# A change to a kernel

A Trainium2 kernel in raw Bass. Each change is traced through the code before it is run; then its result is given, and at the end why.

## The inputs

From the reference program:

~~~python
D_MODEL = 1024
BATCH = 1
SEQ = 256
DEPTH = 2
GRID_W = 64
CTX_LEN = 256
N_MIXERS = 3
D_FF = 4 * D_MODEL
DEEPNORM_ALPHA = (2 * DEPTH) ** 0.25
DEEPNORM_BETA = (8 * DEPTH) ** -0.25
LN_EPS = 1e-5
RMS_EPS = 1e-6
GLA_HEADS = 4
GLA_DK = D_MODEL // 2
GLA_DV = D_MODEL
GLA_HK = GLA_DK // GLA_HEADS
GLA_HV = GLA_DV // GLA_HEADS
GLA_RANK = 16
GLA_GATE_NORM = 16.0
GLA_CHUNK = 64
GLA_IN = 2 * GLA_DK + 2 * GLA_DV + 2 * GLA_RANK
SSD_DI = 2 * D_MODEL
SSD_HEADDIM = 64
SSD_HEADS = SSD_DI // SSD_HEADDIM
SSD_GROUPS = 8
SSD_REP = SSD_HEADS // SSD_GROUPS
SSD_STATE = 128
SSD_CONV = 5
SSD_CHUNK = 64
SSD_GN = SSD_GROUPS * SSD_STATE
SSD_CONV_DIM = SSD_DI + 2 * SSD_GN
SSD_IN = SSD_DI + SSD_CONV_DIM + 2 * SSD_HEADS
HY_ORDER = 2
HY_SHORT = 3
HY_EMB = 33
HY_FW = 64
HY_DECAY_TARGET = 1e-2
HY_FAST_DECAY = 0.3
HY_SLOW_DECAY = 1.5
HY_FILTER_GAIN = 0.05
HEAD_DIM = 64
N_SLOTS = D_MODEL // HEAD_DIM
CONV_CH = D_MODEL // 2
CONV_W = 3
NA_HEADS = N_SLOTS // 2
NA_ROWS = 8
def setup_inputs(seed=0):
    out = dict(first_inputs(seed))
    for name, value in second_inputs(seed + 1).items():
        if name != "x":
            out[name + "_2"] = value
    return out
def setup_inputs(seed=0):
    import zlib
    import numpy as np
    out = dict(_drawn_inputs(seed))
    spreads = {}
    factors = {'gla_b_a2': 3.145,
     'gla_norm': 6.79,
     'ssd_conv_b': 6.527,
     'ssd_d': 5.824,
     'ssd_norm': 6.71,
     'ev_q_g_2': 8.0,
     'ev_k_g_2': 8.0,
     'ev_rpb_2': 8.0,
     'od_cq_g_2': 8.0,
     'od_ck_g_2': 8.0,
     'od_sink_2': 8.0,
     'od_dq_g_2': 8.0,
     'od_dk_g_2': 8.0,
     'od_lam_q2_2': 8.0,
     'od_lam_k2_2': 8.0,
     'od_subln_g_2': 4.792}
    for name, (base, spread) in spreads.items():
        noise = np.random.default_rng([zlib.crc32(name.encode()), seed]).standard_normal(out[name].shape)
        drawn = base * np.exp(spread * noise) if base else spread * noise
        out[name] = jnp.asarray(drawn.astype(out[name].dtype))
    for name, factor in factors.items():
        out[name] = (out[name] * factor).astype(out[name].dtype)
    return out
~~~

## The kernel

This version passes the check below. Parts that the changes do not touch are left out, as marked.

~~~python
from contextlib import ExitStack
import itertools
import math
import numpy as np
import concourse.bass as bass
from concourse import mybir
F32 = mybir.dt.float32
ALU = mybir.AluOpType
ACT = mybir.ActivationFunctionType
AX = mybir.AxisListType
P = 128
EXP_LN = "natural_log_exp_and_others"
D = 1024
KD = D // P
LAT = 256
CTX = 256
TOK = LAT + CTX
ROWS, GRID = 4, 64
# ... lines 19 to 21 left out
SLOTS = 4
SLOT = 4096
NEG = -1e30
ARENA = 23936
C_ID, C_TRIF, C_TRIB, C_ONE, C_HALF, C_COL, C_FLIP, C_IOTA, C_RANK, C_CAP = 0, 128, 256, 384, 512, 640, 704, 832, 960, 968
C_KEPT = 976
C_ROT, C_DUP, C_SWA, C_COS, C_SIN, C_END = 976, 1104, 1360, 1872, 2128, 2384
# ... lines 29 to 65 left out
class Signal:
    def __init__(self, sem):
        self.sem, self.made, self.seen = sem, 0, {}
    def given(self):
        self.made += 1
        return self.sem, 1
    def taken(self, who, n=1):
        self.seen[who] = self.seen.get(who, 0) + n
        return self.sem, self.seen[who]
    def passed(self, who, n=1):
        self.seen[who] = self.seen.get(who, 0) + n
class Chain:
    def __init__(self, eng, sem):
        self.eng, self.sem, self.n = eng, sem, 0
# ... lines 80 to 83 left out
    def wait(self, n=None):
        self.eng.wait_ge(self.sem, self.n if n is None else n)
class Banks:
    def __init__(self, banks, full, free):
        self.banks, self.full_sem, self.free_sem, self.base = banks, full, free, 0
        self.count = len(free)
    def __getitem__(self, i):
        return self.banks[(self.base + i) % self.count]
    def empty(self, pe, i):
        g = self.base + i
        if g >= self.count:
            pe.wait_ge(self.free_sem[g % self.count], g // self.count)
        return self.banks[g % self.count]
    def full(self, eng, i):
        eng.wait_ge(self.full_sem, self.base + i + 1)
        return self.banks[(self.base + i) % self.count]
    def freed(self, eng, i):
        g = self.base + i
        eng.wait_ge(self.free_sem[g % self.count], g // self.count + 1)
    def release(self, eng, i):
        eng.drain().then_inc(*self.free(i))
    def free(self, i):
        return self.free_sem[(self.base + i) % self.count], 1
class Weights:
# ... lines 108 to 114 stand in the diff
        self.dmas[n % SLOTS] += len(pieces)
        pe.wait_ge(self.landed[n % SLOTS], 16 * self.dmas[n % SLOTS])
        return self.view(n)
    def arrived(self, eng, n):
        count = sum(len(self.plan[m][0]) for m in range(n % SLOTS, n + 1, SLOTS))
        eng.wait_ge(self.landed[n % SLOTS], 16 * count)
        return self.view(n)
    def view(self, n):
        pieces, kt = self.plan[n]
        cols = sum(p.shape[-1] for p in pieces)
# ... lines 125 to 130 stand in the diff
        def sb(name, shape):
            return ctx.enter_context(nc.sbuf_tensor(name, shape, F32))
        def sem(name):
            return ctx.enter_context(nc.semaphore(name))
# ... lines 135 to 141 stand in the diff
        rstd_pair = sb("rstd", [P, 2, TOK])
        rstds = [rstd_pair[:, i, :] for i in range(2)]
        eps_cols = sb("eps", [P, 2])
        eps_col = {LN_EPS / ALPHA ** 2: eps_cols[:, 0:1], RMS_EPS: eps_cols[:, 1:2]}
        small = sb("small", [P, 64])
# ... lines 147 to 149 left out
        ident = const[:, C_ID:C_ID + P]
        tri = [const[:, C_TRIF:C_TRIF + P], const[:, C_TRIB:C_TRIB + P]]
        one = const[:, C_ONE:C_ONE + P]
        half = const[:, C_HALF:C_HALF + P]
        full_sem = sem("products")
# ... lines 155 to 160 stand in the diff
            return signals[name]
        ENG = ("pe", "act", "dve")
# ... lines 163 to 190 left out
        for nm in ("ev_q_g_2", "ev_k_g_2", "od_cq_g_2", "od_ck_g_2", "od_dq_g_2", "od_dk_g_2"):
            rowvec(nm, ("twice", I[nm]), 1)
        NR = sum(r[1] for r in rows)
        NT = -(-NR // P)
# ... lines 195 to 197 left out
        def arena_at(off, *dims):
            n = int(np.prod(dims))
            assert off + n <= ARENA, (off, dims)
            v = arena[:, off:off + n]
            if len(dims) == 2:
                v = v.rearrange("p (a b) -> p a b", a=dims[0])
            if len(dims) == 3:
                v = v.rearrange("p (a b c) -> p a b c", a=dims[0], b=dims[1])
            return v
        def bc(ap, n):
            return ap.unsqueeze(2).broadcast_to([ap.shape[0], ap.shape[1], n])
        def bcm(ap, n):
            return ap.unsqueeze(1).broadcast_to([ap.shape[0], n, ap.shape[1]])
        SEQ = {"lat": (0, LAT), "ctx": (LAT, TOK)}
        class Stage:
            products = 0
            guest = None
            joined = False
# ... lines 216 to 224 left out
        def dve_link(ch, ins):
            n = ch(ins)
            ch.wait(n)
# ... lines 228 to 237 left out
        halves = sb("halves", [P, 2, TOK])
# ... lines 239 to 244 left out
        def ada_column(blk, layer, f0, f1, ns):
            m = mods[2 * blk + layer]
            b0 = col[f"ada_b{blk}"] + 48 * layer
            src = ada_cols_bank[:, :].rearrange("p (a b) -> p a b", b=32)
            return dict(out=m[:, f0:f1, 0:ns], in0=src[:, f0:f1, 0:ns], in1=bc(VT[:, b0 + f0:b0 + f1], ns), op=ALU.add)
        def ada_finish(dve, ch, blk, layer, quarters, ns):
            m = mods[2 * blk + layer]
            for q in quarters:
                part = m[:, 8 * q:8 * q + 8, 0:ns]
# ... lines 254 to 260 left out
        class Start(Stage):
            products = 1 + KD + NT
            X, ROWS = 1, 1 + KD
            BLOCKS = 4
            def act(self, act, B, ch):
# ... lines 266 to 279 left out
                def load(dst, src):
                    act.dma_start(dst, src).then_inc(loads.sem, 16)
# ... lines 282 to 307 left out
            def conditions(self, sync):
                cond = S("cond_loads")
                for b, s in enumerate(("", "_2")):
                    for j, nm in enumerate(("c", "c_ctx")):
                        at = 16 * b + 8 * j
                        sync.dma_start(cond_rows[at:at + KD, :], r128(I[nm + s])).then_inc(cond.sem, 16)
                sync.dma_start(const[:, C_ID:C_ID + P], I["const"][:, C_ID:C_ID + P]).then_inc(cond.sem, 16)
# ... lines 315 to 378 left out
        rows_landed, rows_copied, guest_summed = sem("guest_rows_landed"), sem("guest_rows_copied"), sem("guest_summed")
# ... lines 380 to 523 left out
            def __init__(self, ln, m, q, T, snake, rms=False):
                self.ln, self.m, self.q, self.T, self.snake, self.rms = ln, m, q, T, snake, rms
                self.sides = 2 if T == TOK and not rms else 1
                self.products = 1 if ln is None else 2 + rms
                self.at, self.acc, self.sq = KD, n_acc, rl
# ... lines 529 to 661 left out
                    act.wait_ge(S("u_lat").sem, S("u_lat").made)
# ... lines 663 to 682 left out
        def feature_major(pe, B, i, w, c0, x, kt, t0, t1, m=P, ready=None):
# ... lines 684 to 703 left out
        def token_major(pe, B, i, w, c0, c1, x, kt, t):
            bank = B.empty(pe, i)
            for k in range(kt):
                ins = pe.matmul(bank[:, 0:c1 - c0], x[:, k, t * P:t * P + P], w[:, k, c0:c1], start=(k == 0),
                                stop=(k == kt - 1))
            ins.then_inc(full_sem, 1)
        class Residual(Stage):
            products = KD
            def __init__(self, w, x, kt, m, q, T, snake, norm=None, gated=False, ready=None):
                self.norm, self.gated = norm, gated
                self.ready = ready or (lambda pe, k: pe.wait_ge(*S("gated").taken("pe")))
                self.joined = gated or ready is not None
                self.products = KD + (norm.products if norm else 0)
                self.x, self.kt, self.m, self.q, self.T, self.snake = x, kt, m, q, T, snake
                self.per = min(4, SLOT // (kt * P))
                self.w = w
# ... lines 720 to 768 left out
            def __init__(self, v):
                u, n = v.shape[1] // 2, v.shape[2] // 2
                self.u, self.n = u, n
                self.c11, self.c12 = v[:, 0:u, 0:n], v[:, 0:u, n:2 * n]
                self.c21, self.c22 = v[:, u:2 * u, 0:n], v[:, u:2 * u, n:2 * n]
                self.second = v[:, u:2 * u, :].rearrange("p u (s t) -> p u s t", s=2)
# ... lines 775 to 903 left out
                dve.wait_ge(S("u_lat").sem, self.u_ready[0])
# ... lines 905 to 910 left out
            def __init__(self, w1, T, guest=None, ctx=False):
                self.guest, self.ctx, self.w1 = guest, ctx, w1
                self.lay(T, 32, 8, 32 * T)
                self.products = 56 + (KD if ctx else 0)
# ... lines 915 to 954 left out
            def __init__(self, w1, w3, T, guest=None):
                self.guest = guest
                nf = w1.shape[1] // P
                self.w = (w1, w3)
                self.quad = [(c, min(4, nf - c)) for c in range(0, nf, 4)]
                self.lay(T, nf, 2 * len(self.quad), nf * T + 4 * T)
                self.other = arena_at(nf * T, 4, T)
                self.products = len(self.order)
# ... lines 963 to 1110 left out
        def heads(v, off, n=P):
# ... lines 1112 to 1130 left out
            def __init__(self, guest):
                self.guest = guest
# ... lines 1133 to 1459 left out
        class Ssd(Stage):
            joined = True
            steps = [(0, 2), (1, 3), (0, 3), (1, 2), (0, 0), (1, 1), (0, 1), (1, 0)]
            Z_START, Z_TURN, Z_LAST = 2, (2, 2, 2, 2, 2, 2, 0, 2), 0
# ... lines 1464 to 1810 left out
        class EvenProject(Stage):
            joined = True
            FLIPS = [(raw, first, heads, c) for raw, first, heads in m_braw for c in range(0, heads * 384, 512)]
# ... lines 1814 to 2097 left out
        class OddProject(Stage):
# ... lines 2099 to 2132 left out
            def pe(self, pe, B):
                first = dict(cq=0, dq=512, ck=1024, dk=1280, dv=1792)
                for kind, j in self.order:
# ... lines 2136 to 2167 left out
                    elif kind == "lam":
                        pe.wait_ge(*S("lam").taken("pe"))
                        bank = B.empty(pe, i)
                        pe.matmul(bank[:, 0:2], one[0:64, :], small[0:64, 56:58], start=True, stop=True).then_inc(full_sem, 1)
                    if (kind, j) in (("cq", 3), ("dq", 3), ("cv", 3), ("dk", 3), ("dv", 3)):
                        W.used(full_sem, B.base + i + 1)
            def act(self, act, B, ch):
                act.dma_start(late, I["const"][:, C_KEPT:C_END]).then_inc(S("late_const").sem, 16)
                act.dma_start(sinks[:, 0:8], flat(I["od_sink_2"]).partition_broadcast(P)).then_inc(S("bias_loads").sem, 16)
                N = len(self.heads)
                for kind, j in self.order:
# ... lines 2179 to 2181 left out
                    if kind == "square":
                        x, _, T = self.head(j)
                        head_square(act, x, j, T)
                    if kind == "cv":
                        act.activation(m_v[:, j, 0:P], B.full(act, i)[:, 0:P], ACT.Copy).then_inc(*B.free(i))
                    if kind == "dv":
                        act.activation(m_v[:, j, P:P + 512], B.full(act, i)[:, :], ACT.Copy).then_inc(*B.free(i))
                    if kind == "lam":
                        act.activation(small[:, 58:60], B.full(act, i)[:, 0:2], ACT.Exp).then_inc(*B.free(i))
                rstd_drop(act, N)
            def dve(self, dve, B, ch):
# ... lines 2193 to 2195 left out
                dve.tensor_tensor(small[0:64, 57:58], lamv[0:64, 2:3], lamv[0:64, 3:4], ALU.mult).then_inc(*S("lam").given())
                dve.tensor_scalar(sub_gain, vc("subln"), 1.0 - LAM_INIT, None, ALU.mult)
                for kind, j in self.order:
                    i = self.index.get((kind, j))
                    if (kind, j) in self.heads:
                        x, _, T = self.head(self.heads.index((kind, j)))
# ... lines 2202 to 2206 left out
                    if kind == "turn":
                        x, _, T = self.head(j)
# ... lines 2209 to 2225 left out
                        dve.wait_ge(S("bias_loads").sem, 32)
                        dve.tensor_scalar(sinks[:, 8:16], sinks[:, 0:8], -1.0, None, ALU.mult)
# ... lines 2228 to 2311 stand in the diff
                dve.tensor_copy(overflow[:, :], small[0:1, 62:63]).then_inc(*S("overflow_known").given())
# ... lines 2313 to 2325 stand in the diff
                self.name, self.at, self.row, self.rows, self.grouped = name, at, row, rows, grouped
                self.shape = (rows, I[name].shape[3])
            def source(self, expert):
                w = I[self.name][0, bass.ds(expert, 1)].rearrange("e f d -> (e f) d")
                if self.grouped:
                    return w.rearrange("(g f) d -> f g d", g=GROUPS)[self.row:self.row + self.rows]
                return w[self.row:self.row + self.rows, :].rearrange("(k p) c -> p k c", p=P)
        class Experts(Stage):
            def __init__(self, n):
# ... lines 2335 to 2340 stand in the diff
                    if e == 0:
                        order += [("gather", 1, k) for k in range(KD)] + [("slots", 0, i) for i in range(4)]
                    else:
                        order += [("scatter", e - 1, i) for i in range(4)]
                    order += [(kind, e, i) for kind in ("turn", "output") for i in range(self.groups[e])]
                order += [("scatter", NE - 1, i) for i in range(4)]
                self.order = order
                self.index = {ev: i for i, ev in enumerate(order)}
                self.products = len(order)
            def slots(self, e):
                return slice(self.first[e], self.first[e + 1])
            def half(self, n):
                return slice(self.first[4 * n], self.first[4 * n + 4]), self.first[4 * n + 4] - self.first[4 * n]
            def gather_pe(self, pe, B, half_):
                pe.wait_ge(*S("gate_cols").taken("pe"))
                for k in range(KD):
                    i = self.index["gather", half_, k]
# ... lines 2358 to 2364 stand in the diff
                for i in range(4):
                    bank = B.empty(pe, self.index["slots", 0, i])
                    for j in range(2):
# ... lines 2368 to 2384 stand in the diff
                            for g in range(GROUPS):
                                c = m * FE + g * FG
                                ins = pe.matmul(bank[32 * g:32 * g + 32, 0:FG], x, w[:, 0, c:c + FG], start=(k == 0),
                                                stop=(k == KD - 1))
                            if k == KD - 1:
# ... lines 2390 to 2398 stand in the diff
                    bank = B.empty(pe, self.index["turn", e, s])
                    for j, (c, r) in enumerate(FCUTS):
                        ins = pe.transpose(bank[0:r, j * P:j * P + P], m_hid[:, s, c:c + r], ident)
                    ins.then_inc(B.full_sem, 1)
            def output_pe(self, pe, B, e):
                used = S("expert_rows")
                for s in range(self.groups[e]):
# ... lines 2406 to 2412 stand in the diff
                            for c in range(4):
                                ins = pe.matmul(banks[s][32 * c:32 * c + 32, 0:DG], m_turned_hid[0:r, j, s, 32 * g:32 * g + 32],
                                                w[0:r, g, c * DG:c * DG + DG], start=(j == g == 0),
                                                stop=(last and g == GROUPS - 1))
                            if last and g == GROUPS - 1:
# ... lines 2418 to 2426 stand in the diff
                for i in range(4):
                    bank = B.empty(pe, self.index["scatter", e, i])
                    for j in range(2):
                        f = 2 * i + j
                        ins = pe.matmul(bank[:, j * LAT:j * LAT + LAT], m_yt[e % 2][0:32 * self.groups[e], f * P:f * P + P],
                                        m_slot[0:32 * self.groups[e], e, :],
                                        start=True, stop=True)
# ... lines 2434 to 2446 stand in the diff
                        self.scatter_pe(pe, B, e - 1)
# ... lines 2448 to 2450 left out
            def gather_act(self, act, B, half_):
                at, n = self.half(half_)
# ... lines 2453 to 2459 stand in the diff
                    for s in range(self.groups[e]):
                        i = self.index["hidden", e, 2 * s]
                        if e and s < self.groups[e - 1]:
                            B.full(act, self.index["turn", e - 1, s])
                        bank = B.full(act, i)
                        act.activation(m_hid[:, s, :], bank[:, 0:FG], ACT.Silu).then_inc(*B.free(i))
                    if e == 0:
                        self.gather_act(act, B, 1)
                    if e:
                        B.full(act, self.index["output", e - 1, self.groups[e - 1] - 1])
                    for s in range(self.groups[e]):
                        i = self.index["turn", e, s]
# ... lines 2472 to 2484 left out
            def pick(self, dve, half_):
# ... lines 2486 to 2492 stand in the diff
                at, n = self.half(half_)
# ... lines 2494 to 2500 stand in the diff
                self.pick(dve, 0)
                self.pick(dve, 1)
                self.gather_dve(dve, B, 0)
# ... lines 2504 to 2513 stand in the diff
                        bank = B.full(dve, i)
                        B.freed(dve, i - 1)
                        dve.tensor_tensor(m_hid[:, s, :], bank[:, 0:FG], m_hid[:, s, :], ALU.mult).then_inc(*B.free(i))
                    if e == 0:
                        self.gather_dve(dve, B, 1)
                        for i in range(4):
                            at = self.index["slots", 0, i]
                            bank = B.full(dve, at)
                            for j in range(2):
                                e_, r = 2 * i + j, 32 * self.groups[2 * i + j]
                                ins = dve.tensor_copy(m_slot[0:r, e_, :], bank[0:r, j * LAT:j * LAT + LAT])
                            ins.then_inc(*B.free(at))
                    if e:
                        dve_link(ch, dve.drain())
                        for i in range(4):
                            at = self.index["scatter", e - 1, i]
# ... lines 2530 to 2536 left out
        class Store(Stage):
            products = 4
# ... lines 2539 to 2592 left out
        loop_at = len(stages) + 1
        stages += [Experts(n) for n in range(2)]
        if stop is not None:
            stages, loop_at = stages[:mark[stop]], None
# ... lines 2597 to 2600 left out
        block = ctx.enter_context(nc.Block())
        def part(name, st, eng, B, ch):
# ... lines 2603 to 2634 left out
        def _(pe):
            run("pe", pe, None)
        @block.scalar
        def _(act):
            run("act", act, Chain(act, chain_sem["act"]))
        @block.vector
        def _(dve):
            run("dve", dve, Chain(dve, chain_sem["dve"]))
        @block.gpsimd
        def _(pool):
            B, ch = Banks(banks_t, full_sem, free_sem), Chain(pool, chain_sem["pool"])
            barriers = 0
            for n, st in enumerate(stages):
                barriers += bool(n and not st.joined)
# ... lines 2649 to 2651 left out
                    st.pool(pool, B, ch)
# ... lines 2653 to 2685 stand in the diff
    import concourse.bacc as _bacc
# ... lines 2687 to 2704 left out
~~~

## The check

Each version is built for the chip and then run in the instruction-level simulator with its race detector on. The run must end, and the outputs must be finite and agree with the reference within bounds. A version can fail by a data race, a semaphore race, a deadlock, NaN or inf, wrong values, a read of memory that it has not written, or a refusal by the build. The simulator fills memory that was never written with NaN and refuses most reads of bytes that still belong to an earlier tile.

## Change 1, to the kernel above

~~~diff
--- before.py
+++ after.py
@@ -108,7 +108,6 @@
     def __init__(self, slots, landed):
         self.slots, self.landed, self.plan, self.done = slots, landed, [], []
         self.dmas = [0] * SLOTS
-        self.second_pass = None
     def block(self, pe, pieces, kt):
         n = len(self.plan)
         self.plan.append((pieces, kt))
@@ -125,6 +124,40 @@
         return self.slots[n % SLOTS][:, 0:kt * cols].rearrange("p (k c) -> p k c", k=kt)
     def used(self, sem, count):
         self.done.append((sem, count))
+class Ring:
+    def __init__(self, landed):
+        self.landed, self.dmas = landed, [0] * len(landed)
+        self.plan, self.done, self.vacant, self.second_pass = [], [], {}, None
+    def lay(self, parts):
+        self.parts, self.at = parts, (0, 0)
+    def place(self, size):
+        part, off = self.at
+        while off + size > self.parts[part][1].shape[1]:
+            part, off = (part + 1) % len(self.parts), 0
+        self.at = part, off + size
+        return self.parts[part][0], self.parts[part][1][:, off:off + size], off, off + size
+    def block(self, pe, pieces, kt):
+        n = len(self.plan)
+        at = self.place(kt * sum(p.shape[-1] for p in pieces))
+        self.plan.append((pieces, kt, at))
+        self.dmas[n % len(self.landed)] += len(pieces)
+        pe.wait_ge(self.landed[n % len(self.landed)], 16 * self.dmas[n % len(self.landed)])
+        return self.view(n)
+    def view(self, n):
+        return self.plan[n][2][1].rearrange("p (k c) -> p k c", k=self.plan[n][1])
+    def used(self, sem, count):
+        self.done.append((sem, count))
+    def overlapped(self, n):
+        name, _, a, b = self.plan[n][2]
+        return [m for m in range(n) if self.plan[m][2][0] == name and self.plan[m][2][2] < b and a < self.plan[m][2][3]]
+    def empty(self, sync, n):
+        name = self.plan[n][2][0]
+        if not any(self.plan[m][2][0] == name for m in range(n)):
+            for sem, count in self.vacant[name]:
+                sync.wait_ge(sem, count)
+        earlier = self.overlapped(n) + ([n - len(self.landed)] if n >= len(self.landed) else [])
+        if earlier:
+            sync.wait_ge(*self.done[max(earlier)])
 def build(nc, I, out, stop=None):
     ctx = ExitStack()
     with ctx:
@@ -135,7 +168,8 @@
         const = sb("const", [P, C_KEPT])
         hT = sb("hT", [P, KD, TOK])
         uT = sb("uT", [P, KD, TOK])
-        slots = [sb(f"slot{i}", [P, SLOT]) for i in range(SLOTS)]
+        slot_store = sb("slot", [P, SLOTS * SLOT])
+        slots = [slot_store[:, i * SLOT:i * SLOT + SLOT] for i in range(SLOTS)]
         arena = sb("arena", [P, ARENA])
         mods = [sb(f"mod{i}", [P, 48, 2]) for i in range(4)]
         sT = sb("sT", [P, KD, 32])
@@ -155,6 +189,8 @@
         free_sem = [sem(f"bank_free{i}") for i in range(NBANK)]
         W = Weights(slots, [sem(f"weights_landed{i}") for i in range(SLOTS)])
         signals = {}
+        BLOCKS = 11
+        R = Ring([sem(f"rows_landed{i}") for i in range(BLOCKS)])
         def S(name):
             if name not in signals:
                 signals[name] = Signal(sem(name))
@@ -2228,84 +2264,114 @@
         NE = 8
         m_xt = arena_at(0, 2, D)
         r_key, r_rank = arena_at(6240, NE), arena_at(6248, NE)
-        r_more, r_each = arena_at(6256, NE, NE), arena_at(6320, 6 * NE, NE).rearrange("p (i a) b -> p i a b", i=6)
+        r_more, r_each = arena_at(6256, NE, NE), arena_at(6320, 5 * NE, NE).rearrange("p (i a) b -> p i a b", i=5)
+        r_logits = arena_at(6640, LAT)[0:NE, :]
         ranked = sb("ranked", [P, 6, NE])[:, :, :]
         experts_at = ctx.enter_context(nc.sbuf_tensor("experts_at", [1, NE], mybir.dt.int32))
-        lg = arena[:, 6144:6240].rearrange("p (t i e) -> p t i e", t=2, i=6)
+        lg = arena[:, 6144:6240].rearrange("p (i t e) -> p i t e", i=6, t=2)
         routing = sb("routing", [P, 8, NE])
         overflow = ctx.enter_context(nc.sbuf_tensor("overflow", [1, 1], mybir.dt.int32))
         class Router(Stage):
-            LOGITS, TURN, SUMS = 0, 2, 6
-            products = 2 + 4 + 1
+            LOGITS, TOKENS, TURN, COUNTS, PLACES = 0, 2, (1, 3, 4, 5), 6, 7
+            products = 8
             joined = True
             def pe(self, pe, B):
                 w = W.block(pe, [I["moe_router_2"][0]], KD)
-                pe.wait_ge(*S("u_lat").taken("pe", KD))
-                for t in range(2):
-                    token_major(pe, B, t, w, 0, NE, uT, KD, t)
-                W.used(full_sem, B.base + 2)
+                bank = B.empty(pe, self.LOGITS)
+                for k in range(KD):
+                    pe.wait_ge(*S("u_lat").taken("pe"))
+                    ins = pe.matmul(bank[0:NE, 0:LAT], w[:, k, :], uT[:, k, 0:LAT], start=(k == 0), stop=(k == KD - 1))
+                ins.then_inc(full_sem, 1)
+                W.used(full_sem, B.base + self.LOGITS + 1)
                 for i in range(4):
                     t, c = i // 2, i % 2
-                    bank = B.empty(pe, self.TURN + i)
+                    bank = B.empty(pe, self.TURN[i])
                     for j in range(4):
                         ins = pe.transpose(bank[:, j * P:j * P + P], uT[:, 4 * c + j, t * P:t * P + P], ident)
                     ins.then_inc(full_sem, 1)
+                    if i == 0:
+                        B.freed(pe, self.LOGITS)
+                        bank = B.empty(pe, self.TOKENS)
+                        for t in range(2):
+                            ins = pe.transpose(bank[:, t * NE:t * NE + NE], r_logits[:, t * P:t * P + P], ident[0:NE, 0:NE])
+                        ins.then_inc(full_sem, 1)
+                R.vacant["slot"] = W.done[-SLOTS:]
+                R.vacant["uT"] = [(full_sem, B.base + self.TURN[3] + 1)]
                 pe.wait_ge(*S("picked").taken("pe"))
-                bank = B.empty(pe, self.SUMS)
+                bank = B.empty(pe, self.COUNTS)
+                for t in range(2):
+                    ins = pe.matmul(bank[:, 0:NE], one, routing[:, t, :], start=(t == 0), stop=(t == 1))
+                ins.then_inc(full_sem, 1)
+                bank = B.empty(pe, self.PLACES)
                 pe.matmul(bank[:, 0:NE], tri[0], routing[:, 0, :], start=True, stop=True)
-                for c, m in ((1, tri[0]), (2, one)):
-                    pe.matmul(bank[:, c * NE:c * NE + NE], one, routing[:, 0, :], start=True, stop=False)
-                    ins = pe.matmul(bank[:, c * NE:c * NE + NE], m, routing[:, 1, :], start=False, stop=True)
-                ins.then_inc(full_sem, 1)
+                pe.matmul(bank[:, NE:2 * NE], one, routing[:, 0, :], start=True, stop=False)
+                pe.matmul(bank[:, NE:2 * NE], tri[0], routing[:, 1, :], start=False, stop=True).then_inc(full_sem, 1)
+                for i in range(4):
+                    B.freed(pe, self.TURN[i])
+            def turned(self, act, B, i):
+                t, c = i // 2, i % 2
+                bank = B.full(act, self.TURN[i])
+                act.activation(m_xt[:, t, c * 512:c * 512 + 512], bank[:, :], ACT.Copy).then_inc(*B.free(self.TURN[i]))
             def act(self, act, B, ch):
+                self.turned(act, B, 0)
+                self.turned(act, B, 1)
+                act.wait_ge(*S("dti").taken("act"))
                 for t in range(2):
-                    act.wait_ge(*S("dti").taken("act"))
-                    act.activation(lg[:, t, 2, :], lg[:, t, 0, :], ACT.Exp, bias=small[:, 62:63]).then_inc(*S("dtx").given())
-                for i in range(4):
-                    t, c = i // 2, i % 2
-                    bank = B.full(act, self.TURN + i)
-                    act.activation(m_xt[:, t, c * 512:c * 512 + 512], bank[:, :], ACT.Copy).then_inc(*B.free(self.TURN + i))
+                    ins = act.activation(lg[:, 2, t, :], lg[:, 0, t, :], ACT.Exp, bias=small[:, 56 + t:57 + t])
+                ins.then_inc(*S("dtx").given())
+                self.turned(act, B, 2)
+                self.turned(act, B, 3)
             def dve(self, dve, B, ch):
+                l, mx, e, gt, eq, run_ = (lg[:, i, :, :] for i in range(6))
+                mask, share = routing[:, 0:2, :], small[:, 58:60]
+                bank = B.full(dve, self.LOGITS)
+                dve.tensor_copy(r_logits, bank[0:NE, 0:LAT]).then_inc(*B.free(self.LOGITS))
+                bank = B.full(dve, self.TOKENS)
+                dve_link(ch, dve.tensor_copy(l, bank[:, 0:2 * NE].rearrange("p (t e) -> p t e", t=2)))
+                B.release(dve, self.TOKENS)
                 for t in range(2):
-                    l, mx, e, gt, eq, run_ = (lg[:, t, i, :] for i in range(6))
-                    bank = B.full(dve, t)
-                    dve_link(ch, dve.tensor_copy(l, bank[:, 0:NE]))
-                    B.release(dve, t)
-                    dve_link(ch, dve.max(mx, l))
-                    dve.tensor_scalar(small[:, 62:63], mx[:, 0:1], -1.0, None, ALU.mult).then_inc(*S("dti").given())
-                    dve.tensor_scalar(gt, l, mx[:, 1:2], None, ALU.is_gt)
-                    dve_link(ch, dve.tensor_scalar(eq, l, mx[:, 1:2], None, ALU.is_equal))
-                    dve.tensor_tensor_scan(run_, one[:, 0:NE], eq, 0.0, ALU.mult, ALU.add)
-                    dve_link(ch, dve.tensor_reduce(small[:, 63:64], gt, AX.X, ALU.add))
-                    dve_link(ch, dve.tensor_scalar(run_, run_, small[:, 63:64], None, ALU.add))
-                    dve_link(ch, dve.scalar_tensor_tensor(out=eq, in0=run_, scalar=2.0, in1=eq, op0=ALU.is_le, op1=ALU.mult))
-                    dve.wait_ge(*S("dtx").taken("dve"))
-                    dve_link(ch, dve.tensor_tensor(routing[:, t, :], gt, eq, ALU.add))
-                    dve_link(ch, dve.tensor_tensor(l, routing[:, t, :], e, ALU.mult))
-                    dve_link(ch, dve.tensor_reduce(small[:, 63:64], l, AX.X, ALU.add))
-                    dve_link(ch, dve.reciprocal(small[:, 63:64], small[:, 63:64]))
-                    dve_link(ch, dve.tensor_scalar(routing[:, 4 + t, :], l, small[:, 63:64], None, ALU.mult))
+                    ins = dve.max(mx[:, t, :], l[:, t, :])
+                dve_link(ch, ins)
+                dve.tensor_scalar(small[:, 56:58], mx[:, :, 0], -1.0, None, ALU.mult).then_inc(*S("dti").given())
+                second = bc(mx[:, :, 1], NE)
+                dve.tensor_tensor(gt, l, second, ALU.is_gt)
+                dve_link(ch, dve.tensor_tensor(eq, l, second, ALU.is_equal))
+                for t in range(2):
+                    ins = dve.tensor_tensor_scan(run_[:, t, :], one[:, 0:NE], eq[:, t, :], 0.0, ALU.mult, ALU.add)
+                dve_link(ch, dve.tensor_reduce(share, gt, AX.X, ALU.add))
+                dve_link(ch, dve.tensor_tensor(run_, run_, bc(share, NE), ALU.add))
+                dve_link(ch, dve.scalar_tensor_tensor(out=eq, in0=run_, scalar=2.0, in1=eq, op0=ALU.is_le, op1=ALU.mult))
+                dve_link(ch, dve.tensor_tensor(mask, gt, eq, ALU.add))
                 S("picked").given()
                 dve.drain().then_inc(S("picked").sem, 1)
-                bank = B.full(dve, self.SUMS)
-                place = routing[:, 2:4, :].rearrange("p t e -> p (t e)")
-                dve_link(ch, dve.tensor_tensor(place, bank[:, 0:2 * NE], routing[:, 0:2, :].rearrange("p t e -> p (t e)"),
-                                               ALU.mult))
-                dve_link(ch, dve.tensor_scalar(place, place, -1.0, None, ALU.add))
+                dve.wait_ge(*S("dtx").taken("dve"))
+                dve_link(ch, dve.tensor_tensor(l, mask, e, ALU.mult))
+                dve_link(ch, dve.tensor_reduce(share, l, AX.X, ALU.add))
+                dve_link(ch, dve.reciprocal(share, share))
+                dve.tensor_tensor(routing[:, 4:6, :], l, bc(share, NE), ALU.mult)
                 count, number = routing[:, 6, :], const[:, C_IOTA:C_IOTA + NE]
-                dve.tensor_copy(routing[:, 7, :], number)
-                dve_link(ch, dve.tensor_copy(count, bank[:, 2 * NE:3 * NE]))
-                B.release(dve, self.SUMS)
-                dve_link(ch, dve.scalar_tensor_tensor(out=r_key, in0=count, scalar=float(NE), in1=number, op0=ALU.mult,
+                bank = B.full(dve, self.COUNTS)
+                dve.tensor_copy(count, bank[:, 0:NE])
+                dve_link(ch, dve.scalar_tensor_tensor(out=r_key, in0=bank[:, 0:NE], scalar=float(NE), in1=number, op0=ALU.mult,
                                                       op1=ALU.subtract))
+                B.release(dve, self.COUNTS)
                 dve_link(ch, dve.tensor_tensor(r_more, bcm(r_key, NE), bc(r_key, NE), ALU.is_gt))
                 dve_link(ch, dve.tensor_reduce(r_rank, r_more, AX.X, ALU.add))
                 dve_link(ch, dve.tensor_tensor(r_more, bcm(r_rank, NE), bc(const[:, C_RANK:C_RANK + NE], NE), ALU.is_equal))
-                for i in range(6):
+                dve_link(ch, dve.tensor_tensor(r_each[:, 0, :, :], r_more, bcm(number, NE), ALU.mult))
+                dve_link(ch, dve.tensor_reduce(ranked[:, 5, :], r_each[:, 0, :, :], AX.X, ALU.add))
+                dve.tensor_copy(experts_at[:, :], ranked[0:1, 5, :]).then_inc(*S("ranked").given())
+                place = routing[:, 2:4, :].rearrange("p t e -> p (t e)")
+                bank = B.full(dve, self.PLACES)
+                dve_link(ch, dve.tensor_tensor(place, bank[:, 0:2 * NE], mask.rearrange("p t e -> p (t e)"), ALU.mult))
+                B.release(dve, self.PLACES)
+                dve_link(ch, dve.tensor_scalar(place, place, -1.0, None, ALU.add))
+                for i in range(5):
                     ins = dve.tensor_tensor(r_each[:, i, :, :], r_more, bcm(routing[:, 2 + i, :], NE), ALU.mult)
                 dve_link(ch, ins)
-                dve_link(ch, dve.tensor_reduce(ranked, r_each, AX.X, ALU.add))
-                dve.tensor_copy(experts_at[:, :], ranked[0:1, 5, :]).then_inc(*S("ranked").given())
+                dve_link(ch, dve.tensor_reduce(ranked[:, 0:5, :], r_each, AX.X, ALU.add))
+            @staticmethod
+            def dve_overflow(dve, ch):
                 dve_link(ch, dve.tensor_tensor(r_key[0:1, :], ranked[0:1, 4, :], const[0:1, C_CAP:C_CAP + NE], ALU.subtract))
                 dve_link(ch, dve.tensor_reduce(small[0:1, 63:64], r_key[0:1, :], AX.X, ALU.max))
                 dve_link(ch, dve.tensor_scalar(small[0:1, 62:63], small[0:1, 63:64], 0.0, None, ALU.is_gt))
@@ -2313,13 +2379,12 @@
         FE = I["moe_w1_2"].shape[3]
         GROUPS, FG, DG = 4, FE // 4, D // 4
         FCUTS = [(c, min(P, FG - c)) for c in range(0, FG, P)]
-        m_sel = arena_at(2048, 2, NE * P)
-        m_selg = arena_at(4096, 2, NE * P)
-        m_slot = arena_at(6144, NE, LAT)
-        m_x = arena_at(8192, KD, NE * P)
-        m_hid = arena_at(16384, GROUPS, FG)
-        m_turned_hid = arena_at(17792, len(FCUTS), GROUPS, P)
-        m_yt = [arena_at(19328 + i * D, D) for i in range(2)]
+        m_slot = arena_at(13312, NE, LAT)
+        m_hid = arena_at(15360, GROUPS, FG)
+        m_turned_hid = arena_at(16768, len(FCUTS), GROUPS, P)
+        m_yt = [halves[:, :, :].rearrange("p a t -> p (a t)"), rstd_pair[:, :, :].rearrange("p a t -> p (a t)")]
+        RING_PARTS = [("slot", slot_store[:, :]), ("uT", uT[:, :, :].rearrange("p k t -> p (k t)")),
+                      ("arena", arena[:, 2048:13312])]
         place, gate = ranked[:, 0:2, :], ranked[:, 2:4, :]
         class ExpertRows:
             def __init__(self, name, at, row, rows, grouped):
@@ -2335,6 +2400,11 @@
                 self.n = n
                 self.groups = [4] * NE if n else FIRST_GROUPS
                 self.first = [32 * sum(self.groups[:at]) for at in range(NE + 1)]
+                every = self.first[NE]
+                self.joined = n == 0
+                self.x = arena_at(5120 if n else 18304, KD, every)
+                self.sel = arena_at(18304 if n else 2048, 2, every)
+                self.selg = arena_at(20352 if n else 2048 + 2 * every, 2, every)
                 order = [("gather", 0, k) for k in range(KD)]
                 for e in range(NE):
                     order += [("hidden", e, i) for i in range(2 * self.groups[e])]
@@ -2358,7 +2428,7 @@
                     bank = B.empty(pe, i)
                     at, n = self.half(half_)
                     for t in range(2):
-                        ins = pe.matmul(bank[:, 0:n], m_xt[:, t, k * P:k * P + P], m_sel[:, t, at], start=(t == 0), stop=(t == 1))
+                        ins = pe.matmul(bank[:, 0:n], m_xt[:, t, k * P:k * P + P], self.sel[:, t, at], start=(t == 0), stop=(t == 1))
                     ins.then_inc(B.full_sem, 1)
             def slots_pe(self, pe, B):
                 pe.wait_ge(*S("gate_cols").taken("pe"))
@@ -2368,17 +2438,16 @@
                         for t in range(2):
                             e = 2 * i + j
                             ins = pe.transpose(bank[0:32 * self.groups[e], j * LAT + t * P:j * LAT + t * P + P],
-                                               m_selg[:, t, self.slots(e)], ident)
+                                               self.selg[:, t, self.slots(e)], ident)
                     ins.then_inc(B.full_sem, 1)
             def hidden_pe(self, pe, B, e):
-                if e % 4 == 0:
-                    for k in range(KD):
-                        B.freed(pe, self.index["gather", e // 4, k])
                 used = S("expert_rows")
                 for k in range(KD):
-                    w = W.block(pe, [ExpertRows(nm, e, k * P, P, False) for nm in ("moe_w1_2", "moe_w3_2")], 1)
+                    w = R.block(pe, [ExpertRows(nm, e, k * P, P, False) for nm in ("moe_w1_2", "moe_w3_2")], 1)
+                    if e % 4 == 0:
+                        B.freed(pe, self.index["gather", e // 4, k])
                     for s in range(self.groups[e]):
-                        x = m_x[:, k, self.first[e] + 32 * s:self.first[e] + 32 * s + 32]
+                        x = self.x[:, k, self.first[e] + 32 * s:self.first[e] + 32 * s + 32]
                         for m in range(2):
                             i = self.index["hidden", e, 2 * s + m]
                             bank = B.empty(pe, i) if k == 0 else B[i]
@@ -2390,9 +2459,9 @@
                                 ins.then_inc(B.full_sem, 1)
                     if k < KD - 1:
                         ins.then_inc(*used.given())
-                        W.used(used.sem, used.made)
+                        R.used(used.sem, used.made)
                     else:
-                        W.used(B.full_sem, B.base + i + 1)
+                        R.used(B.full_sem, B.base + i + 1)
             def turn_pe(self, pe, B, e):
                 for s in range(self.groups[e]):
                     B.freed(pe, self.index["hidden", e, 2 * s + 1])
@@ -2406,7 +2475,7 @@
                     B.freed(pe, self.index["turn", e, s])
                 banks = [B.empty(pe, self.index["output", e, s]) for s in range(self.groups[e])]
                 for j, (f, r) in enumerate(FCUTS):
-                    w = W.block(pe, [ExpertRows("moe_w2_2", e, f, r, True)], GROUPS)
+                    w = R.block(pe, [ExpertRows("moe_w2_2", e, f, r, True)], GROUPS)
                     last = j == len(FCUTS) - 1
                     for g in range(GROUPS):
                         for s in range(self.groups[e]):
@@ -2418,9 +2487,9 @@
                                 ins.then_inc(B.full_sem, 1)
                     if not last:
                         ins.then_inc(*used.given())
-                        W.used(used.sem, used.made)
+                        R.used(used.sem, used.made)
                     else:
-                        W.used(B.full_sem, B.base + self.index["output", e, self.groups[e] - 1] + 1)
+                        R.used(B.full_sem, B.base + self.index["output", e, self.groups[e] - 1] + 1)
             def scatter_pe(self, pe, B, e):
                 for s in range(self.groups[e]):
                     B.freed(pe, self.index["output", e, s])
@@ -2434,13 +2503,16 @@
                     ins.then_inc(B.full_sem, 1)
             def pe(self, pe, B):
                 if self.n == 1:
-                    W.second_pass = len(W.plan)
+                    R.second_pass = len(R.plan)
+                R.lay(RING_PARTS[0:2] if self.n else RING_PARTS)
                 self.gather_pe(pe, B, 0)
                 for e in range(NE):
                     self.hidden_pe(pe, B, e)
                     if e == 0:
                         self.gather_pe(pe, B, 1)
                         self.slots_pe(pe, B)
+                        if self.n == 0:
+                            R.vacant["arena"] = [(B.full_sem, B.base + self.index["slots", 0, 3] + 1)]
                         for i in range(4):
                             B.freed(pe, self.index["slots", 0, i])
                     else:
@@ -2453,7 +2525,7 @@
                 for k in range(0, KD, 2):
                     i = self.index["gather", half_, k]
                     bank = B.full(act, i)
-                    act.activation(m_x[:, k, at], bank[:, 0:n], ACT.Copy).then_inc(*B.free(i))
+                    act.activation(self.x[:, k, at], bank[:, 0:n], ACT.Copy).then_inc(*B.free(i))
             def act(self, act, B, ch):
                 self.gather_act(act, B, 0)
                 for e in range(NE):
@@ -2486,7 +2558,7 @@
                 for t in range(2):
                     for e in range(4 * half_, 4 * half_ + 4):
                         iota = const[:, C_IOTA:C_IOTA + 32 * self.groups[e]]
-                        dve.tensor_scalar(m_sel[:, t, self.slots(e)], iota, place[:, t, e:e + 1], None, ALU.is_equal)
+                        dve.tensor_scalar(self.sel[:, t, self.slots(e)], iota, place[:, t, e:e + 1], None, ALU.is_equal)
                 S("gate_cols").given()
                 dve.drain().then_inc(S("gate_cols").sem, 1)
             def gather_dve(self, dve, B, half_):
@@ -2494,7 +2566,7 @@
                 for k in range(1, KD, 2):
                     i = self.index["gather", half_, k]
                     bank = B.full(dve, i)
-                    dve.tensor_copy(m_x[:, k, at], bank[:, 0:n]).then_inc(*B.free(i))
+                    dve.tensor_copy(self.x[:, k, at], bank[:, 0:n]).then_inc(*B.free(i))
             def dve(self, dve, B, ch):
                 if self.n:
                     dve_link(ch, dve.tensor_tensor(place, place, bcm(const[:, C_CAP:C_CAP + NE], 2), ALU.subtract))
@@ -2504,10 +2576,12 @@
                 for t in range(2):
                     for e in range(NE):
                         iota = const[:, C_IOTA:C_IOTA + 32 * self.groups[e]]
-                        dve.tensor_scalar(m_selg[:, t, self.slots(e)], iota, place[:, t, e:e + 1], gate[:, t, e:e + 1],
+                        dve.tensor_scalar(self.selg[:, t, self.slots(e)], iota, place[:, t, e:e + 1], gate[:, t, e:e + 1],
                                           ALU.is_equal, ALU.mult)
                 S("gate_cols").given()
                 dve.drain().then_inc(S("gate_cols").sem, 1)
+                if self.n == 0:
+                    Router.dve_overflow(dve, ch)
                 for e in range(NE + 1):
                     for s in range(self.groups[e] if e < NE else 0):
                         i = self.index["hidden", e, 2 * s + 1]
@@ -2653,33 +2727,40 @@
                 B.base += st.products
         @block.sync
         def _(sync):
-            def stream(blocks):
-                chosen = {}
-                for n in blocks:
-                    pieces, kt = W.plan[n]
+            def stream():
+                for n, (pieces, kt) in enumerate(W.plan):
                     if n >= SLOTS:
                         sync.wait_ge(*W.done[n - SLOTS])
                     v = W.view(n)
                     at = 0
                     for piece in pieces:
                         c = piece.shape[-1]
-                        if isinstance(piece, ExpertRows):
-                            if piece.at not in chosen:
-                                sync.wait_ge(S("ranked").sem, 1)
-                                chosen[piece.at] = sync.value_load(experts_at[0:1, piece.at:piece.at + 1], min_val=0,
-                                                                   max_val=NE - 1)
-                            src = piece.source(chosen[piece.at])
-                        else:
-                            src = piece.rearrange("(k p) c -> p k c", p=P)
-                        sync.dma_start(v[0:src.shape[0], :, at:at + c], src).then_inc(W.landed[n % SLOTS], 16)
+                        sync.dma_start(v[:, :, at:at + c], piece.rearrange("(k p) c -> p k c", p=P))\
+                            .then_inc(W.landed[n % SLOTS], 16)
+                        at += c
+            def stream_experts(blocks):
+                sync.wait_ge(S("ranked").sem, 1)
+                chosen = {}
+                for n in blocks:
+                    pieces, kt, _ = R.plan[n]
+                    R.empty(sync, n)
+                    v = R.view(n)
+                    at = 0
+                    for piece in pieces:
+                        if piece.at not in chosen:
+                            chosen[piece.at] = sync.value_load(experts_at[0:1, piece.at:piece.at + 1], min_val=0, max_val=NE - 1)
+                        src, c = piece.source(chosen[piece.at]), piece.shape[-1]
+                        sync.dma_start(v[0:src.shape[0], :, at:at + c], src).then_inc(R.landed[n % BLOCKS], 16)
                         at += c
             stages[0].conditions(sync)
-            stream(range(W.second_pass or len(W.plan)))
+            stream()
+            if loop_at is not None:
+                stream_experts(range(R.second_pass))
             if loop_at is not None:
                 sync.wait_ge(*S("overflow_known").taken("sync"))
                 again = sync.value_load(overflow[0:1, 0:1], min_val=0, max_val=1)
                 with sync.If(again > 0):
-                    stream(range(W.second_pass, len(W.plan)))
+                    stream_experts(range(R.second_pass, len(R.plan)))
 _OUTS = [((1, 256, 1024), "float32")]
 _STOP = None
 def kernel(**inputs):
~~~

### Trace

1. The diff, hunk by hunk.
- `Weights` drops `second_pass`; a new class `Ring` places blocks in parts and lists the overlaps.
- The four slot tensors become slices of `slot_store` (16384 columns); `R` is built with 11 landing semaphores `rows_landed{i}`.
- Router: logits are made expert-major, copied to `r_logits` (arena 6640) and transposed back; there are 8 products instead of 7; `lg` is laid out (i t e); counts and places are separate banks; ACT takes its bias from `small[:, 56 + t]`; overflow arithmetic moves to `dve_overflow`.
- Expert layout: `m_slot` 13312, `m_hid` 15360, `m_turned_hid` 16768, `m_yt` on `halves` and `rstd_pair`; `RING_PARTS` are slot, uT and arena 2048:13312.
- Experts: `x`, `sel`, `selg` are per pass; `joined` holds for n == 0; blocks come from `R`; the gather wait moves behind each block; `R.vacant["arena"]` is set after `slots_pe`.
- sync: `stream()` for `W`, then `stream_experts` for `R`, with `R.empty` before each load.

2. Router PE order. Products are LOGITS 0, TURN[0] 1, TOKENS 2, TURN[1..3] 3, 4, 5, COUNTS 6, PLACES 7. The PE issues logits, the first turn, then `B.freed(pe, self.LOGITS)` and the tokens, then three more turns. That matches the indices one by one, so `full_sem` numbers the products correctly. DVE frees LOGITS after waiting for product 0 only, so the wait after turn 0 is reachable. ACT copies turn 0, then turn 1 (product 3), which needs TOKENS, which needs only that DVE copy. No cycle here.

3. Router operands. The transposes of `r_logits[:, t * P:t * P + P]` have 8 input partitions with `ident[0:NE, 0:NE]`, output [128, 8]: legal. `r_logits` is written by DVE before the free that the PE awaits. `r_each` is 5*64 = 320 columns from 6320, ending at 6640, where `r_logits` begins: adjacent, no overlap. `scalar_tensor_tensor` for `r_key` has one PSUM tensor, within the PSUM page's limit of one VectorE PSUM input. The bias columns 56 and 57 are written in one DVE instruction that signals `dti`, and ACT waits for it once, before both Exps; `dtx` is given once and taken once. `share` is first written by the reduce, linked, then read; its rewrite follows links too.

4. `u_lat` is now taken one at a time, with `uT[:, k, 0:LAT]` read in the order k = 0..7. Is the producer's order also 0..7? The norm's writing lines are left out, and it carries a `snake` flag, so this cannot be decided from the page. It stays open, without weight.

5. Sizes for the ring. `m_hid` is [4, FG] between 15360 and 16768, which is 1408 columns, as before between 16384 and 17792. `m_turned_hid` spans 16768 to 18304 = 1536 = 3*4*128, so `FCUTS` has three cuts. Packed tightly, FG = 352, FE = 1408, cuts 128, 128, 96. With x at 18304 and ARENA 23936 there remain 5632 = 8*704, so a first pass of 22 groups fits exactly if FIRST_GROUPS sums to 22; its line is left out. For n = 0, `sel` 2048 + 2*704 = 3456 and `selg` ends at 4864, clear of the router scratch at 6144. For n = 1, x is 5120 + 8*1024 = 13312, meeting `m_slot`; `selg` ends at 22400. Space closes.

6. The ring's placement in pass 0. A hidden block has two pieces of FE columns and kt = 1: 2816 columns. `R.lay(RING_PARTS)` starts at slot offset 0.
- Block 0: slot 0..2816. Block 1: to 5632. Block 2: to 8448. Block 3: to 11264. Block 4: to 14080.
- Block 5: 14080 + 2816 = 16896 > 16384, so uT 0..2816 (uT holds 8*512 = 4096).
- Block 6: 5632 > 4096, so arena 0..2816.
- Block 7: arena 2816..5632.
These eight are exactly expert 0's k = 0..7. Thus expert 0's hidden weights for k = 6 and k = 7 lie in the arena part.

7. What must sync await before block 6? `R.empty(sync, 6)`: no earlier block has name "arena", so it executes `for sem, count in self.vacant[name]: sync.wait_ge(sem, count)`. The entry is `R.vacant["arena"] = [(B.full_sem, B.base + self.index["slots", 0, 3] + 1)]`. It guards `sel` and `selg` at arena 2048 to 4864, which the gather matmuls and slot transposes read, so the guarded reads are real.

8. When is that count reached? The order list is gather 0 (indices 0..7), hidden 0, then gather 1 and the four slots entries. With g groups for expert 0, hidden 0 takes indices 8 to 7 + 2g, gather 1 the next 8, and slots the next 4; the wait is for base + 8 + 2g + 8 + 4. The PE raises `full_sem` by one per product in program order, and the printed `pe` runs `self.hidden_pe(pe, B, e)` first, then `self.gather_pe(pe, B, 1)` and `self.slots_pe(pe, B)`.

9. Can `hidden_pe` for e = 0 finish without block 6? For k = 6 it calls `R.block`, which emits `pe.wait_ge(self.landed[6], 16 * 2)`. Of the blocks laid so far, only block 6 raises `rows_landed6`, by sync's two DMAs. The hidden products raise `full_sem` only under `if k == KD - 1`, so at k = 6 the count stands at base + 8. Sync waits for base + 20 + 2g; the PE waits for sync. Neither moves, on any schedule. Could smaller FE avoid it? Seven blocks in slot plus one in uT would need 2*FE ≤ 2340, so FG ≤ 292; the region pitch of 1408 in both layouts speaks for 352, but FE's value itself comes from an input shape not printed.

10. Remaining places. Slot vacancy `W.done[-SLOTS:]` covers the last four `W` blocks, and uT waits for the last turn product, both before expert 0: reachable. Reuse of a part waits for `self.done[max(earlier)]`; the tensor-engine page says matmuls complete in program order, so the latest covers the others. The landing semaphore of block n is reused only after block n - 11 was consumed, so two loads never share a count. The moved `B.freed` of the gathers precedes the first read of `self.x[:, k]` for e = 0 and e = 4. `dve_overflow` runs before the hidden products and reads `ranked`, already linked; sync reaches `overflow_known` only after all pass-0 loads.

11. Weighing. The cycle of steps 7 to 9 is met on every schedule once the router ends, and nothing printed breaks it: PE at expert 0, k = 6 awaits `rows_landed6`, and sync awaits slot products that stand behind that matmul. The open order question of step 4 rests on unseen lines and ranks below. The forecast is that the run stalls for ever in the first expert of pass 0; the residual doubt is FE and the unseen order of `uT`.

Verdict before the run: it deadlocks (chance of passing: 7 in 100).

### Result

The version deadlocked.

~~~text
DeadlockException: Deadlock detected!
simulate(): machine quiescent with 17 timeline(s) still parked — deadlock:
  core 0 I-17403: parked on SemWait { wait: SyncWait { sync_type: semaphore, id: 199, ant_name: Some("expert_products"), wait_mode: sem_ge_imm, wait_value: Some(9), wait_reg: None }, receive_overhead_ns: 8 }
  core 0 I-23496: parked on SemWait { wait: SyncWait { sync_type: semaphore, id: 199, ant_name: Some("expert_products"), wait_mode: sem_ge_imm, wait_value: Some(10), wait_reg: None }, receive_overhead_ns: 11 }
  core 0 I-26271: parked on SemWait { wait: SyncWait { sync_type: semaphore, id: 96, ant_name: Some("barrier_Pool_Activation_PE_DVE_SP_gather"), wait_mode: sem_ge_imm, wait_value: Some(4), wait_reg: None }, receive_overhead_ns: 8 }
[cut]
~~~

## Trying a fix

Steps 7 to 9 found this. The message's waits on `expert_products` for 9 and 10 are for the first two hidden products of expert 0; the count stops at 8. Blocks placed before `slots_pe` must stay out of the arena part, which may join the ring only afterwards.

~~~diff
--- before.py
+++ after.py
@@ -2505,5 +2505,5 @@
                 if self.n == 1:
                     R.second_pass = len(R.plan)
-                R.lay(RING_PARTS[0:2] if self.n else RING_PARTS)
+                R.lay(RING_PARTS[0:2])
                 self.gather_pe(pe, B, 0)
                 for e in range(NE):
@@ -2514,4 +2514,5 @@
                         if self.n == 0:
                             R.vacant["arena"] = [(B.full_sem, B.base + self.index["slots", 0, 3] + 1)]
+                            R.parts = RING_PARTS
                         for i in range(4):
                             B.freed(pe, self.index["slots", 0, i])
~~~

Blocks 6 and 7 now wrap to slot columns 0 to 5632 and wait for blocks 0 and 1, whose `expert_rows` counts the PE reaches first. The three output blocks still fit slot and uT, so the arena starts with expert 1, behind reachable slot products. `R.at` stays valid because the first two parts are unchanged. The remaining risk is a fault later in the passes that the stall hid, such as a race on the moved `m_yt` or the arena scratch; it seems small. Chance of passing: 86 in 100.

The patched version passed the check.

The pass confirms that keeping the arena out of the ring until `slots_pe` has been issued ends the stall; the patched version was not run on a chip. The patch cures the fault. It gives up expert 0's arena space: blocks 6 and 7 wait for blocks 0 and 1 to be used. Those block numbers, and the output blocks' fit, rest on the inferred FE. Issuing the second gather and the slots before expert 0's `hidden_pe` is another place to mend it, if `order` and the ACT and DVE code follow the same order.

## Why change 1 failed

The rule is in the code: a wait must not depend on work queued behind it. The earlier kernel used four fixed slots outside the arena, so for its space a load waited only for the use of the block four before it. A chip would hang too (not run); the Trainium skill's hang page lists unsatisfiable semaphore waits as a cause.

The trace in hindsight. The forecast was right, and steps 7 to 9 decided it; they hold. FE = 1408 was inferred from the layout pitch, and the group sum of 22 rested on a left-out line; the message prints neither. The `u_lat` order of step 4 did not stop the run before the experts, and the patched version, which leaves it alone, passes, which settles it for the simulator. Step 10 did not examine `dve_overflow` writing `r_key`, which lies in the arena part; no run here shows a race there.

To carry over. When loads are moved into memory that a later product vacates, place the blocks by hand and check that the vacating product does not stand behind an instruction that waits for a block in that memory, neither in the same queue nor through other waits.
